# A change to a kernel

A Trainium2 kernel in Tile. Each change is traced through the code before it is run; then its result is given, and at the end why.

## The inputs

From the reference program:

~~~python
D_MODEL = 1024
BATCH = 1
SEQ = 256
DEPTH = 2
DEEPNORM_ALPHA = (2.0 * DEPTH) ** 0.25
DEEPNORM_BETA = (8.0 * DEPTH) ** -0.25
LN_EPS = 1e-5
N_ATTN_HEADS = 8
REL_BUCKETS = 32
REL_MAX_DIST = 2048
A_HEADS = 8
A_HEAD_DIM = D_MODEL // 16
A_WIDTH = A_HEADS * A_HEAD_DIM
A_PATTERNS = ((128, 1), (512, 4), (2048, 16))
A_BLOCK = 128
B_HEADS = 4
B_HEAD_DIM = D_MODEL // 8
B_WIDTH = B_HEADS * B_HEAD_DIM
B_CHUNK = 128
B_CONV = 4
AB_AQ = 0
AB_AK = AB_AQ + A_WIDTH
AB_AV = AB_AK + A_WIDTH
AB_BQ = AB_AV + A_WIDTH
AB_BK = AB_BQ + B_WIDTH
AB_BV = AB_BK + B_WIDTH
AB_BO = AB_BV + B_WIDTH
AB_BI = AB_BO + B_WIDTH
AB_BF = AB_BI + B_HEADS
AB_PROJ = AB_BF + B_HEADS
AB_MIX = A_WIDTH + B_WIDTH
C_HEADS = 8
C_GROUPS = 2
C_HPG = C_HEADS // C_GROUPS
C_HEAD_DIM = D_MODEL // 8
C_WIDTH = C_HEADS * C_HEAD_DIM
CMP_BLOCK = 32
CMP_STRIDE = 16
CMP_HIDDEN = 256
SLC_BLOCK = 64
SLC_TOP_N = 16
WIN = 512
C_QBLOCK = 64
C_OFF_KV = C_WIDTH
C_PROJ = C_OFF_GATE + 3 * C_HEADS
CHUNK = 64
def setup_inputs(seed=0):
    out = dict(first_inputs(seed))
    for name, value in second_inputs(seed + 1).items():
        if name != "x":
            out[name + "_2"] = value
    return out
def setup_inputs(seed=0):
    import zlib
    import numpy as np
    out = dict(_drawn_inputs(seed))
    spreads = {}
    factors = {'rel_bias': 4.0,
     'ab_head_norm': 6.595,
     'c_gate_b': 8.0,
     'c_cmp_pos': 3.538,
     'moe_br_g': 6.474,
     'moe_br_e': 8.0,
     'b_gate_2': 4.577,
     'gla_norm_g_2': 7.397,
     'sgu_ln_g_2': 7.342,
     'sgu_ln_b_2': 8.0,
     'sgu_b_2': 7.096}
    for name, (base, spread) in spreads.items():
        noise = np.random.default_rng([zlib.crc32(name.encode()), seed]).standard_normal(out[name].shape)
        drawn = base * np.exp(spread * noise) if base else spread * noise
        out[name] = jnp.asarray(drawn.astype(out[name].dtype))
    for name, factor in factors.items():
        out[name] = (out[name] * factor).astype(out[name].dtype)
    return out
~~~

## The kernel

This version passes the check below. Parts that the changes do not touch are left out, as marked.

~~~python
import math
from contextlib import ExitStack
import numpy as np
import concourse.bacc as _bacc
import concourse.bass as bass
import concourse.tile as _tile
from concourse import mybir
from concourse._compat import with_exitstack
from concourse.bass_utils import run_bass_kernel_spmd
F32 = mybir.dt.float32
F32R = mybir.dt.float32r
F16 = mybir.dt.float16
I32 = mybir.dt.int32
U32 = mybir.dt.uint32
U8 = mybir.dt.uint8
AF = mybir.ActivationFunctionType
OP = mybir.AluOpType
AX = mybir.AxisListType
PSUM = bass.MemoryType.PSUM
DRAM = bass.MemoryType.DRAM
P = 128
T = 256
D = 1024
KD = 8
EPS = 1e-5
ALPHA = 4.0 ** 0.25
NEG = -1.0e30
N_NATIVE = 10
N_AHEAD = 20
G_EARLY = 2
WQ_ENGS = lambda nc: (nc.gpsimd,)
G_MODES = (2, 0, 2, 1)
class Ctx:
    pass
def f32(ap):
    return ap.bitcast(F32)
def load_w(K, src, first=0):
    r = [None, None]
    for h in (first, 1 - first):
        r[h] = K.ring.tile([P, 2048], F32, name="w", tag="w")
        K.nc.sync.dma_start(r[h], src[:, h * 2048:(h + 1) * 2048])
    return r
def load_wk(K, src, first=0):
    return [w.rearrange("p (k c) -> p k c", k=4) for w in load_w(K, src, first)]
def split(K, srcs, shape, eng=None):
    eng = eng or K.nc.vector
    wh = K.spl.tile([P] + list(shape), F32R, name="wh", tag="wh")
    wl = K.spl.tile([P] + list(shape), F32R, name="wl", tag="wl")
    n = shape[0] // len(srcs)
    for i, src in enumerate(srcs):
        s = slice(i * n, (i + 1) * n)
        K.nc.scalar.copy(wh[:, s], src)
        eng.tensor_sub(wl[:, s], src, f32(wh[:, s]))
    return wh, wl
def proj_x(K, xh, xl, w, ncg, evac, engs=(None,)):
    nc = K.nc
    for cg in range(ncg):
        wh, wl = split(K, [v[:, :, cg * P:(cg + 1) * P] for v in w], [KD, P],
                       engs[cg % len(engs)])
        ps = K.ps.tile([P, T], F32, name="px", tag="ps")
        for k in range(KD):
            nc.tensor.matmul(ps, wh[:, k], xh[:, k], start=(k == 0), stop=False)
            nc.tensor.matmul(ps, wh[:, k], xl[:, k], start=False, stop=False)
        for k in range(KD):
            nc.tensor.matmul(ps, wl[:, k], xh[:, k], start=False, stop=(k == KD - 1))
        evac(cg, ps)
def mm_t(K, ps, xh, xl, w, n, order=(0, 2, 4, 6)):
    nc = K.nc
    for k0 in order:
        first, last = k0 == order[0], k0 == order[-1]
        wh, wl = split(K, [w[k0 // 4][:, k0 % 4:k0 % 4 + 2]], [2, n])
        for t in range(2):
# ... lines 73 to 76 left out
            for k in range(k0, k0 + 2):
                nc.tensor.matmul(ps[t], xh[:, k, tt], wl[:, k - k0], start=False,
                                 stop=last and k == k0 + 1)
def proj_t(K, xh, xl, w, n, evac):
    ps = [K.ps.tile([P, n], F32, name=f"pt{t}", tag="ps") for t in range(2)]
    mm_t(K, ps, xh, xl, w, n)
    for t in range(2):
        evac(t, ps[t])
def proj_small(K, xh, xl, w, n, ps):
    nc = K.nc
    wh, wl = split(K, [w], [KD, n])
    for k in range(KD):
        nc.tensor.matmul(ps, wh[:, k], xh[:, k], start=(k == 0), stop=False)
        nc.tensor.matmul(ps, wh[:, k], xl[:, k], start=False, stop=False)
    for k in range(KD):
        nc.tensor.matmul(ps, wl[:, k], xh[:, k], start=False, stop=(k == KD - 1))
def out_proj(K, yh, yl, src, order=(0, 2, 4, 6)):
    nc = K.nc
    ps = []
    for n in range(2):
        w = load_wk(K, src[n], order[0] // 4)
        ps.append([K.ps.tile([P, 512], F32, name=f"po{n}{t}", tag="ps") for t in range(2)])
# ... lines 99 to 111 left out
def rstd_of(K, var, n, nm):
    r = K.small.tile([P, n], F32, name="rs" + nm, tag="rs" + nm)
    K.nc.vector.tensor_scalar_add(r, var, EPS)
    K.nc.gpsimd.tensor_tensor(r, r, K.mhalf[:, :n], OP.pow)
    return r
def ln_core(K, z, t, width=1024):
    nc = K.nc
    nb = width // 512
    st = K.small.tile([P, nb, 6], F32, name="bst", tag=f"bst{nb}")
    for b in range(nb):
        nc.vector.bn_stats(st[:, b], z[:, b * 512:(b + 1) * 512])
    mv = K.small.tile([P, 2], F32, name="bmv", tag="bmv")
    nc.vector.bn_aggr(mv, st)
    r = rstd_of(K, mv[:, 1:2], 1, "ln")
    nmr = K.small.tile([P, 1], F32, name="nmr", tag="nmr")
    nc.vector.scalar_tensor_tensor(nmr, mv[:, 0:1], -1.0, r, op0=OP.mult, op1=OP.mult)
    return r, nmr
def make_xt(K, h, x32=None):
    nc = K.nc
    xh = K.xt.tile([P, KD, T], F32R, name="xh", tag="xh")
    xl = K.xt.tile([P, KD, T], F32R, name="xl", tag="xl")
    for t in range(2):
        tt = slice(t * P, (t + 1) * P)
        for k in range(0, KD, 4):
            pool = K.pa if (k // 4 + t) % 2 else K.psu
            ps = pool.tile([P, 4, P], F32, name="pxt", tag="pa" if pool is K.pa else "psu")
            for j in range(4):
# ... lines 139 to 144 left out
def layer_norm(K, z, gi, need_xt=True, x32=None):
    nc = K.nc
    gb, bb = K.affine(gi)
    for t in range(2):
        st = K.small.tile([P, 2, 6], F32, name="bst", tag="bst2")
        for b in range(2):
            nc.vector.bn_stats(st[:, b], z[:, t, b * 512:(b + 1) * 512])
        mv = K.small.tile([P, 2], F32, name="bmv", tag="bmv")
# ... lines 153 to 155 left out
        for b in range(2):
            bs = slice(b * 512, (b + 1) * 512)
            nc.vector.scalar_tensor_tensor(z[:, t, bs], z[:, t, bs], r, bb[:, bs], op0=OP.mult, op1=OP.add)
    return z, make_xt(K, z, x32) if need_xt else None
def mixer_ab(K, xh, xl, load_consts):
    nc = K.nc
    with ExitStack() as c:
        pool = c.enter_context(K.tc.tile_pool(name="mab", bufs=1))
        wk = c.enter_context(K.tc.tile_pool(name="mabw", bufs=2))
        yh = K.yt.tile([P, KD, T], F32R, name="yh", tag="yh")
        yl = K.yt.tile([P, KD, T], F32R, name="yl", tag="yl")
        wg = K.ring.tile([P, 2048], F32, name="w", tag="w").rearrange("p (k c) -> p k c", c=64)[:, 0:KD]
        nc.sync.dma_start(wg, K.A["ab_wg"])
        gbias = pool.tile([64, 1], F32, name="gbias")
        nc.sync.dma_start(gbias, K.A["ab_gb"])
        cw = pool.tile([P, 8, 4], F32, name="cw")
# ... lines 172 to 174 left out
        pg = K.ps.tile([64, T], F32, name="pg", tag="ps")
        proj_small(K, xh, xl, wg, 64, pg)
        gi = pool.tile([4, T], F32, name="gi")
        gf = pool.tile([4, T], F32, name="gf")
        nc.scalar.activation(gi, pg[0:4], AF.Identity, bias=gbias[0:4])
        nc.scalar.activation(gf, pg[32:36], AF.Identity, bias=gbias[32:36])
        e = pool.tile([4, T], F32, name="ge")
# ... lines 182 to 189 left out
        M = pool.tile([4, T], F32, name="gM")
        r = gi
        sc = pool.tile([4, T], F32, name="gsc")
        em = pool.tile([4, T], F32, name="gem")
        m1 = pool.tile([4, 1], F32, name="gm1")
        for ch in range(2):
            s = slice(ch * P, (ch + 1) * P)
            nc.vector.tensor_tensor_scan(b[:, s], ls[:, s], ls[:, s], 0.0, op0=OP.add, op1=OP.bypass)
            nc.vector.tensor_sub(r[:, s], gi[:, s], b[:, s])
            nc.vector.tensor_tensor_scan(M[:, s], r[:, s], r[:, s], 0.0 if ch == 0 else m1,
                                         op0=OP.max, op1=OP.max)
            if ch == 0:
# ... lines 202 to 205 left out
        cols = pool.tile([P, 2, 12], F32, name="gcols")
        for ch in range(2):
            s = slice(ch * P, (ch + 1) * P)
            pc = K.pa.tile([P, 12], F32, name="pc", tag="pa")
            nc.tensor.transpose(pc[:, 0:4], r[:, s], K.ident[0:4, 0:4])
            nc.tensor.transpose(pc[:, 4:8], em[:, s], K.ident[0:4, 0:4])
            if ch == 1:
                nc.tensor.transpose(pc[:, 8:12], sc[:, s], K.ident[0:4, 0:4])
                nc.vector.tensor_copy(cols[:, ch], pc)
            else:
                nc.vector.tensor_copy(cols[:, ch, 0:8], pc[:, 0:8])
        bqk = K.ring.tile([P, 2048], F32, name="w", tag="w").rearrange("p (h t) -> p h t", t=T)
        def conv(c2, w):
            def evac(cg, ps):
                g = c2 * 4 + cg
                xp = wk.tile([P, T + 3], F32, name="xp", bufs=1)
                nc.vector.memset(xp[:, 0:3], 0.0)
                nc.scalar.copy(xp[:, 3:], ps)
                ac = wk.tile([P, T], F32, name="ac")
                nc.vector.tensor_scalar_mul(ac, xp[:, 0:T], cw[:, g, 0:1])
                for j in range(1, 4):
                    nc.vector.scalar_tensor_tensor(ac, xp[:, j:j + T], cw[:, g, j:j + 1], ac,
                                                   op0=OP.mult, op1=OP.add)
                nc.scalar.activation(bqk[:, g], ac, AF.Silu)
            proj_x(K, xh, xl, w, 4, evac)
        conv(0, wq)
        qT = pool.tile([P, 4, T], F32, name="aqT")
        kT = pool.tile([P, 4, T], F32, name="akT")
        av = pool.tile([P, 2, 512], F32, name="av")
# ... lines 235 to 238 left out
        hg = pool.tile([P, 512], F32, name="hg")
        nc.sync.dma_start(hg, K.A["ab_hg"].to_broadcast([P, 512]))
        bias = K.ring.tile([P, 2048], F32, name="w", tag="w").rearrange("p (h t) -> p h t", t=T)
        nc.sync.dma_start(bias, K.A["biasraw"])
        nc.vector.tensor_add(bias, bias, K.c_mab.unsqueeze(1).to_broadcast([P, 8, T]))
        PT = pool.tile([P, 2, 4, P], F32, name="gPT")
        wkc = pool.tile([P, 4], F32, name="gwk")
        for h in range(4):
            pm = K.pa.tile([P, T], F32, name="pm", tag="pa")
# ... lines 248 to 251 left out
            nm = wk.tile([P, 1], F32, name="wnm")
            nc.vector.tensor_sub(nm, cols[:, 0, h:h + 1], pm[:, 127:128])
            nc.scalar.activation(wkc[:, h:h + 1], nm, AF.Exp)
        bv = pool.tile([P, 2, 4, 130], F32, name="bv")
# ... lines 256 to 260 left out
        ktok = pool.tile([P, 4, P], F32, name="ktok")
        pk = K.pa.tile([P, 4, P], F32, name="pk", tag="pa")
# ... lines 263 to 265 left out
        Cst = pool.tile([P, 4, 130], F32, name="Cst")
        for h in range(4):
            vw = wk.tile([P, 130], F32, name="vw")
            nc.vector.tensor_scalar_mul(vw, bv[:, 0, h], wkc[:, h:h + 1])
            pC = K.pa.tile([P, 130], F32, name="pC", tag="pa")
            nc.tensor.matmul(pC, ktok[:, h], vw, start=True, stop=True)
            nc.scalar.copy(Cst[:, h], pC)
        qs = pool.tile([P, 4, P], F32, name="qs")
        pq = K.pa.tile([P, 4, P], F32, name="pqs", tag="pa")
# ... lines 275 to 277 left out
        hs = pool.tile([P, 2, 4, P], F32, name="hs")
        for ch in range(2):
            s = slice(ch * P, (ch + 1) * P)
            pS = K.pa.tile([P, 4, P], F32, name="pS", tag="pa")
            for h in range(4):
                nc.tensor.matmul(pS[:, h], bqk[:, 4 + h, s], bqk[:, h, s], start=True, stop=True)
            SP = wk.tile([P, 4, P], F32, name="SP", bufs=1)
            nc.vector.scalar_tensor_tensor(SP, pS, scale, PT[:, ch], op0=OP.mult, op1=OP.mult)
            den = wk.tile([P, 4], F32, name="den")
            st = wk.tile([P, 4, 6], F32, name="hst")
            mv = wk.tile([P, 4, 2], F32, name="hmv")
            pn = [K.psu.tile([P, 2, 130], F32, name="pn", tag="psu") for _ in range(2)]
# ... lines 290 to 301 left out
            var = wk.tile([P, 4], F32, name="hvar")
# ... lines 303 to 313 left out
        def attention(hpp):
            PTs = []
            for i in range(2):
                q = slice(64 * i, 64 * i + 64)
                PTa = wk.tile([P, 2, 2, T], F32, name="PTa")
                PTs.append(PTa)
                for t in range(2):
                    nk = P * (t + 1)
                    tt = slice(t * P, (t + 1) * P)
                    ps = K.psu.tile([P, 2, nk], F32, name="pl", tag="psu")
# ... lines 324 to 326 left out
                    s = wk.tile([P, 2, nk], F32, name="sl", tag=f"sl{t}", bufs=3)
                    softmax_rows(K, wk, s, ps, bias[:, 4 * hpp + i:4 * hpp + i + 3:2, T - nk:], 2)
                    pt = K.pa.tile([P, 2, t + 1, P], F32, name="ptr", tag="pa")
# ... lines 330 to 333 left out
            for a in range(2):
                hp = 2 * hpp + a
                po = K.pa.tile([P, T], F32, name="po", tag="pa")
# ... lines 337 to 345 left out
        def gated():
            bo = pool.tile([P, 2, 512], F32, name="bo")
            w = load_wk(K, K.A["ab_w"][6])
            proj_t(K, xh, xl, w, 512, lambda t, ps: nc.scalar.activation(bo[:, t], ps, AF.Sigmoid))
            for ch in range(2):
# ... lines 351 to 354 left out
                py = K.ps.tile([P, 4, P], F32, name="py", tag="ps")
# ... lines 356 to 363 left out
def softmax_rows(K, wk, s, ps, bias, n, gate=None):
    nc = K.nc
    nc.vector.tensor_add(s, ps, bias)
    nm = wk.tile([P, n], F32, name="nm", tag=f"nm{n}")
    sm = wk.tile([P, n], F32, name="sm", tag=f"sm{n}")
# ... lines 369 to 376 left out
def mixer_c(K, xh, xl):
    nc, A = K.nc, K.A
    with ExitStack() as c:
        pool = c.enter_context(K.tc.tile_pool(name="mc", bufs=1))
        wk = c.enter_context(K.tc.tile_pool(name="mcw", bufs=2))
        yh = K.yt.tile([P, KD, T], F32R, name="yh", tag="yh")
        yl = K.yt.tile([P, KD, T], F32R, name="yl", tag="yl")
        def sm(shape, name, dt=F32):
            return pool.tile([P] + list(shape), dt, name=name)
# ... lines 386 to 398 left out
        gb = pool.tile([24, 1], F32, name="gbc")
        nc.sync.dma_start(gb, A["c_gb"])
        wg = K.ring.tile([P, 2048], F32, name="w", tag="w")[:, 0:192].rearrange("p (k c) -> p k c", c=24)
        nc.sync.dma_start(wg, A["c_wg"])
        gt = sm([2, 24], "gt")
        pg = K.ps.tile([24, T], F32, name="pgc", tag="ps")
        proj_small(K, xh, xl, wg, 24, pg)
        gT = pool.tile([24, T], F32, name="gT")
        nc.scalar.activation(gT, pg, AF.Sigmoid, bias=gb)
        pgt = K.pa.tile([P, 2, 24], F32, name="pgt", tag="pa")
# ... lines 409 to 412 left out
        def q_proj(b):
            w = load_wk(K, A["c_w"][b])
            proj_x(K, xh, xl, w, 4, lambda cg, ps: nc.scalar.mul(qT[:, 4 * b + cg], ps, P ** -0.5))
# ... lines 416 to 429 left out
        for kd in range(2):
# ... lines 431 to 437 left out
            ph = K.ps.tile([P, T], F32, name="ph", tag="ps")
            for b in range(4):
                w1 = K.ring.tile([P, 2048], F32, name="w", tag="w")
                nc.sync.dma_start(w1, A["c_w1"][kd, b])
                w1 = w1.rearrange("p (c n) -> p c n", c=8)
                for j in range(8):
                    q = 32 * (j % 4)
                    nc.tensor.matmul(ph[q:q + 32], tp[:, 8 * b + j], w1[:, j],
                                     start=(b == 0 and j < 4), stop=(b == 3 and j >= 4))
            part = wk.tile([P, T], F32, name="part", bufs=1)
            nc.scalar.copy(part, ph)
            for cc in range(2):
                pq = K.ps.tile([P, 32], F32, name="pq", tag="ps")
                nc.tensor.matmul(pq, part[:, cc * P:(cc + 1) * P], K.c_qsum, start=True, stop=True)
                nc.scalar.activation(hid[:, kd, cc], pq, AF.Gelu_apprx_tanh)
        pk = K.ps.tile([P, 32], F32, name="pkc", tag="ps")
# ... lines 454 to 462 left out
        pv = K.ps.tile([P, 2, P], F32, name="pvc", tag="ps")
# ... lines 464 to 468 left out
        def scores(h):
            g = h // 4
            PTa = wk.tile([P, 2, 2, T], F32, name="PTa", bufs=3)
            for t in range(2):
                nk = P * (t + 1)
                tt = slice(t * P, (t + 1) * P)
                ps = K.psu.tile([P, 2, nk], F32, name="pl", tag="psu")
                for b in range(2):
                    nc.tensor.matmul(ps[:, b], qT[:, h, tt], kT[:, b, g, 0:nk], start=True, stop=True)
                s = wk.tile([P, 2, nk], F32, name="sl", tag=f"sl{t}", bufs=3)
                softmax_rows(K, wk, s, ps, bias[:, h, T - nk:].unsqueeze(1).to_broadcast([P, 2, nk]), 2,
                             gt[:, t, 8 + h:17 + h:8])
                pt = K.pa.tile([P, 2, t + 1, P], F32, name="ptr", tag="pa")
                for b in range(2):
                    for kt in range(t + 1):
                        nc.tensor.transpose(pt[:, b, kt], s[:, b, kt * P:(kt + 1) * P], K.ident)
                nc.scalar.copy(PTa[:, :, 0:t + 1, tt], pt)
            return PTa
        def mix(h, PTa):
            g, j = h // 4, h % 4
            po = K.ps.tile([P, T], F32, name="po", tag="ps")
            r = slice(32 * j, 32 * j + 32)
            for b in range(2):
                e = slice(g * P, (g + 1) * P)
                nc.tensor.matmul(po, v[:, 0, b, e], PTa[:, b, 0], start=(b == 0), stop=False)
                nc.tensor.matmul(po[:, P:], v[:, 1, b, e], PTa[:, b, 1, P:], start=False, stop=False)
            nc.tensor.matmul(po, vc[r, g], pcT[r, g], start=False, stop=True)
            nc.scalar.copy(yh[:, h], po)
            nc.vector.tensor_sub(yl[:, h], po, f32(yh[:, h]))
        pcT = sm([2, T], "pcT")
        def compressed(g):
            for t in range(2):
                tt = slice(t * P, (t + 1) * P)
                ps = K.ps.tile([P, 4, 16], F32, name="plc", tag="ps")
# ... lines 503 to 505 left out
                s = wk.tile([P, 4, 16], F32, name="slc")
                nc.vector.tensor_add(s, ps, cb[:, t, 4 * g:4 * g + 4])
                mx = wk.tile([P, 4], F32, name="mxc")
# ... lines 509 to 516 left out
                pc = wk.tile([P, 4, 32], F32, name="pc")
                nc.vector.memset(pc[:, :, 16:32], 0.0)
                nc.vector.tensor_mul(pc[:, :, 0:16], s, mx.unsqueeze(2).to_broadcast([P, 4, 16]))
                pt = K.pa.tile([P, P], F32, name="ptc", tag="pa")
# ... lines 521 to 530 left out
MORE = 8
TURNS = (2, 4, 6, 8, 10, 12, 13, 14)
def moe(K, l, xh, xl):
    nc, A, tc = K.nc, K.A, K.tc
    with ExitStack() as c:
        mp = c.enter_context(tc.tile_pool(name="moe", bufs=1))
        mw = c.enter_context(tc.tile_pool(name="moew", bufs=2))
        more = c.enter_context(tc.tile_pool(name="more", bufs=MORE))
        turn = [0]
        def page():
            turn[0] += 1
            if turn[0] % 15 in TURNS:
                return more.tile([P, 2048], F32, name="wm")
            return K.ring.tile([P, 2048], F32, name="w", tag="w")
        def sm(shape, name, dt=F32):
            return mp.tile([P] + list(shape), dt, name=name)
        wr = K.ring.tile([P, 2048], F32, name="w", tag="w")[:, 0:160].rearrange("p (k c) -> p k c", c=20)
        nc.sync.dma_start(wr, A["moe_wr"][l])
        br = mp.tile([20, 1], F32, name="br")
        nc.sync.dma_start(br, A["moe_br"][l])
        pr = K.ps.tile([20, T], F32, name="pr", tag="ps")
        proj_small(K, xh, xl, wr, 20, pr)
        lgT = mp.tile([20, T], F32, name="lgT")
        nc.scalar.activation(lgT, pr, AF.Identity, bias=br)
        lg = sm([2, 20], "lg")
        plg = K.pa.tile([P, 2, 20], F32, name="plg2", tag="pa")
# ... lines 557 to 559 left out
        xth = [K.spl.tile([P, D], F32R, name="xth", tag="wh") for _ in range(2)]
        xtl = [K.spl.tile([P, D], F32R, name="xtl", tag="wl") for _ in range(2)]
# ... lines 562 to 614 left out
        pp = K.ps.tile([P, 3, 16], F32, name="pp", tag="ps")
# ... lines 616 to 633 left out
        nun = mp.tile([1, 1], I32, name="nun")
        nc.vector.tensor_copy(nun, ends[0:1, 15:16])
        def slots(first, name):
            v = sm([2, 16], "v" + name)
            ok = sm([2, 16], "ok" + name)
            base = K.c_e64 if first else beg
            for t in range(2):
                if first:
                    nc.vector.scalar_tensor_tensor(v[:, t], pos[:, t], 1.0, base, op0=OP.add, op1=OP.add)
                    nc.vector.tensor_scalar(ok[:, t], pos[:, t], 63.5, None, OP.is_le)
                else:
                    nc.vector.scalar_tensor_tensor(v[:, t], base, 64.0, pos[:, t], op0=OP.mult, op1=OP.add)
                    nc.vector.tensor_scalar_add(v[:, t], v[:, t], -63.0)
                    nc.vector.tensor_scalar(ok[:, t], pos[:, t], 63.5, None, OP.is_ge)
            nc.vector.tensor_mul(v, v, ok)
            s = sm([2, 2], "s" + name)
            q = sm([2, 16], "q" + name)
            for k in range(2):
                nc.vector.tensor_mul(q, v, mk[:, k])
                nc.vector.tensor_reduce(s[:, k], q, AX.X, OP.add)
            nc.vector.tensor_scalar_add(s, s, -1.0)
            return s
        iota = sm([1024], "iota", F16)
        nc.gpsimd.iota(iota, pattern=[[1, 1024]], base=0, channel_multiplier=0,
                       allow_small_or_imprecise_dtypes=True)
        def dispatch(s, g):
            io = iota[:, g * T:(g + 1) * T]
            sel = K.spl.tile([P, 2, T], F32R, name="sel", tag="wh")
            for t in range(2):
                nc.vector.tensor_scalar(sel[:, t], io, s[:, 0, t:t + 1], None, OP.is_equal)
                nc.vector.scalar_tensor_tensor(sel[:, t], io, s[:, 1, t:t + 1], f32(sel[:, t]),
                                               op0=OP.is_equal, op1=OP.add)
            xc = K.xt.tile([P, KD, T], F32, name="xc", tag="xl" if g % 2 else "xh")
            for k in range(0, KD, 2):
                ps = K.psu.tile([P, 2, T], F32, name="pxc", tag="psu")
                for j in range(2):
                    dd = slice((k + j) * P, (k + j + 1) * P)
                    for t in range(2):
                        nc.tensor.matmul(ps[:, j], xth[t][:, dd], sel[:, t], start=(t == 0), stop=False)
                        nc.tensor.matmul(ps[:, j], xtl[t][:, dd], sel[:, t], start=False, stop=(t == 1))
                if k % 4:
                    nc.vector.tensor_copy(xc[:, k:k + 2], ps)
                else:
                    nc.scalar.copy(xc[:, k:k + 2], ps)
            sgt = mw.tile([P, 2, T], F32, name="sgt")
            for t in range(2):
                sgs = K.spl.tile([P, 2, T], F32, name="sg", tag="wl")
                for i in range(2):
                    nc.vector.tensor_scalar(sgs[:, i], io, s[:, i, t:t + 1], w[:, i, t:t + 1],
                                            op0=OP.is_equal, op1=OP.mult)
                nc.vector.tensor_add(sgs[:, 0], sgs[:, 0], sgs[:, 1])
                ps = K.pa.tile([P, 2, P], F32, name="psg", tag="pa")
                for q in range(2):
                    nc.tensor.transpose(ps[:, q], sgs[:, 0, q * P:(q + 1) * P], K.ident)
                nc.scalar.copy(sgt[:, :, t * P:(t + 1) * P], ps)
            return xc, sgt
        def pair(xc, c0, sel_t, load):
            gu = []
            for m in ("moe_wg", "moe_wu"):
                ps = K.ps.tile([P, 512], F32, name="p" + m, tag="ps")
                for h in range(2):
                    wt = [load(m, e, h).rearrange("p (k c) -> p k c", k=4) for e in range(2)]
                    for k in range(4):
                        for e in range(2):
                            cc = slice(64 * e, 64 * e + 64)
                            nc.tensor.matmul(ps[cc], xc[:, 4 * h + k, c0 + 64 * e:c0 + 64 * e + 64], wt[e][:, k],
                                             start=(h + k == 0), stop=(h == 1 and k == 3))
                gu.append(ps)
            hh = mw.tile([P, 512], F32, name="hh")
            nc.scalar.activation(hh, gu[0], AF.Silu)
            nc.vector.tensor_mul(hh, gu[1], hh)
            pt = K.pa.tile([P, 4, P], F32, name="pht", tag="pa")
            for k in range(4):
                nc.tensor.transpose(pt[:, k], hh[:, k * P:(k + 1) * P], K.ident)
            ht = mw.tile([P, 4, P], F32, name="ht")
            nc.scalar.copy(ht, pt)
            py = [K.ps.tile([P, 512], F32, name=f"py{n}", tag="ps") for n in range(2)]
            for h in range(2):
                wt = [load("moe_wd", e, h).rearrange("p (k c) -> p k c", k=2) for e in range(2)]
                for n in range(2):
                    for k in range(2):
                        for e in range(2):
                            cc = slice(64 * e, 64 * e + 64)
                            nc.tensor.matmul(py[n][cc], ht[:, 2 * h + k, cc],
                                             wt[e][:, k, n * 512:(n + 1) * 512],
                                             start=(h + k == 0), stop=(h == 1 and k == 1))
            y = mw.tile([P, 2, 512], F32, name="ysl", bufs=1)
            for n in range(2):
                nc.scalar.copy(y[:, n], py[n])
            for t in range(2):
                for n in range(2):
                    ps = K.ps.tile([P, 512], F32, name="psc", tag="ps")
                    nc.tensor.matmul(ps, sel_t[:, t * P:(t + 1) * P], y[:, n], start=True, stop=True)
                    hs = K.h[:, t, n * 512:(n + 1) * 512]
                    nc.vector.tensor_add(hs, hs, ps)
        sl = slots(True, "a")
        quarter = [dispatch(sl, 0)]
        for t in range(2):
            nc.vector.tensor_scalar_mul(K.h[:, t], K.h[:, t], ALPHA)
        for p in range(8):
            def load(m, e, h, p=p):
                wt = page()
                nc.sync.dma_start(wt, A[m][l, 2 * p + e, :, h * 2048:(h + 1) * 2048])
                return wt
            pair(quarter[p // 2][0], (p % 2) * P, quarter[p // 2][1][:, p % 2], load)
            if p % 2 == 0 and p < 6:
                quarter.append(dispatch(sl, p // 2 + 1))
        so = slots(False, "b")
        rows = sm([2, 8], "rows", U32)
        c1 = sm([8, 16], "c1")
        c2 = sm([8, 16], "c2")
# ... lines 745 to 751 left out
        for h in range(2):
            nc.vector.tensor_scalar(c2[:, 0, 0:8], eu, 256.0, float(l * 16 * 256 + h), op0=OP.mult, op1=OP.add)
            nc.vector.tensor_scalar(rows[:, h], c2[:, 0, 0:8], K.c_p2, None, OP.add)
        rv = nc.values_load(nun[0:1, 0:1], min_val=0, max_val=7,
                            skip_runtime_bounds_check_because="at most 512 / 64 - 1 units overflow")
        with tc.If(rv > 0):
            for j in range(4):
                with ExitStack() as ic:
                    if j:
                        ic.enter_context(tc.If(rv > 2 * j))
                    if j % 2 == 0:
                        xo, sgo = dispatch(so, j // 2)
                    def load(m, e, h, j=j):
                        wt = page()
                        u = 2 * j + e
                        nc.gpsimd.indirect_dma_start(
                            out=wt, out_offset=None, in_=A[m].rearrange("l e p (h c) -> (l e p h) c", h=2),
                            in_offset=bass.IndirectOffsetOnAxis(ap=rows[:, h, u:u + 1], axis=0))
                        return wt
                    pair(xo, (j % 2) * P, sgo[:, j % 2], load)
def mixer_g(K, l, xh, xl):
    nc, A = K.nc, K.A
    with ExitStack() as c:
        pool = c.enter_context(K.tc.tile_pool(name=f"mg{l}", bufs=1))
        wk = c.enter_context(K.tc.tile_pool(name=f"mgw{l}", bufs=2))
        yh = K.yt.tile([P, KD, T], F32R, name="yh", tag="yh")
        yl = K.yt.tile([P, KD, T], F32R, name="yl", tag="yl")
        def sm(shape, name, dt=F32, p=P):
            return pool.tile([p] + list(shape), dt, name=name)
# ... lines 781 to 784 left out
        wa = K.ring.tile([P, 2048], F32, name="w", tag="w")[:, 0:256].rearrange("p (k c) -> p k c", c=32)
        nc.sync.dma_start(wa, A["g_wa"][l])
        gn = sm([P], "gn")
        nc.sync.dma_start(gn, A["g_gn"][l].to_broadcast([P, P]))
        sl = sm([2, 512], "sln")
        nc.sync.dma_start(sl[:, 0], A["g_sln"][l, 0:1].to_broadcast([P, 512]))
        nc.sync.dma_start(sl[:, 1], A["g_sln"][l, 1:2].to_broadcast([P, 512]))
        ws = sm([4, P], "ws")
        nc.sync.dma_start(ws, A["g_ws"][l])
# ... lines 794 to 797 left out
        lf = wk.tile([P, 7, P], F32, name="lf", bufs=1)
        nc.sync.dma_start(lf, A["g_lm"])
        nc.vector.tensor_copy(lm, lf)
        pa = K.ps.tile([32, T], F32, name="pa", tag="ps")
# ... lines 802 to 805 left out
        for j in range(2):
            pl = K.ps.tile([P, T], F32, name="plg", tag="ps")
# ... lines 808 to 822 left out
        def evac(cg, ps):
            if cg < 2:
                nc.scalar.mul(qT[:, cg], ps, 0.125)
            else:
                nc.scalar.copy(kT[:, cg - 2], ps)
        proj_x(K, xh, xl, w, 4, evac)
# ... lines 829 to 834 left out
        at = [sm([2, 2, P], f"at{i}") for i in range(2)]
# ... lines 836 to 841 left out
        def scores(q, k, i):
            ps = K.pa.tile([P, 2, 2, P], F32, name="pga", tag="pa")
            r = slice(64 * i, 64 * i + 64)
            for t in range(2):
                for j in range(2):
                    tt = slice(t * P, (t + 1) * P)
                    nc.tensor.matmul(ps[:, t, j], k[r, j, tt], q[r, j, tt], start=True, stop=True)
            return ps
# ... lines 850 to 853 left out
        for lv in range(8):
            m = 1 << lv
            ee = wk.tile([P, 2, T], F32, name="ee")
            def halves(x):
                x = x.rearrange("p j t -> p (j t)").rearrange("p (n a m) -> p n a m", a=2, m=m)
                return x[:, :, 0], x[:, :, 1]
# ... lines 860 to 868 left out
            for i in range(2):
# ... lines 870 to 874 left out
                else:
                    ps = K.pa.tile([P, 2, P], F32, name="pgo", tag="pa")
# ... lines 877 to 883 left out
        for t in range(2):
            r, nmr = ln_core(K, vg[:, t], t, 512)
            nc.scalar.activation(vg[:, t], vg[:, t], AF.Identity, bias=nmr, scale=r)
            nc.vector.tensor_mul(vg[:, t], vg[:, t], sl[:, 0])
            nc.vector.tensor_add(vg[:, t], vg[:, t], sl[:, 1])
            ps = K.pa.tile([P, 4, P], F32, name="psv", tag="pa")
            for g in range(4):
# ... lines 891 to 896 left out
            py = K.pa.tile([P, 4, P], F32, name="py", tag="pa")
# ... lines 898 to 901 left out
        on = sm([2, 4, P], "on")
        for t in range(2):
            po = K.pa.tile([P, 4, P], F32, name="pgov", tag="pa")
# ... lines 905 to 910 left out
            ss = wk.tile([P, 4], F32, name="gss")
            jk = wk.tile([P, P], F32, name="gjk")
# ... lines 913 to 923 left out
        for t in range(2):
            nc.vector.tensor_mul(sr[:, t], sr[:, t], on[:, t])
            tt = slice(t * P, (t + 1) * P)
            py = K.pa.tile([P, 4, P], F32, name="py", tag="pa")
# ... lines 928 to 932 left out
NTOP = [16, 8, 5, 4, 3, 2, 2, 2] + [1] * 8
OFFS = [sum(NTOP[:i]) for i in range(16)]
NCAND = sum(NTOP)
TG = 16
NG = T // TG
def peer(K, l, xh, xl, x32, n_native, n_ahead):
    nc, A, tc = K.nc, K.A, K.tc
    NB = P // 2
    with ExitStack() as c:
        pa = c.enter_context(tc.tile_pool(name=f"pe{l}", bufs=1))
        hpool = c.enter_context(tc.tile_pool(name=f"peh{l}", bufs=n_ahead))
        dp = c.enter_context(tc.tile_pool(name=f"ped{l}", bufs=1, space=DRAM))
        gd = dp.tile([NG, P, P * TG], F32, name="gd")
        pick = pa.tile([P, 3, T], F32, name="pick")
        H = {}
        def u_phase(b):
            w = K.ring.tile([P, 2048], F32, name="w", tag="w")
            nc.sync.dma_start(w, A["p_u"][l, b])
            w = w.rearrange("p (b k e) -> p b k e", b=2, k=KD)
            ps = K.psu.tile([P, 2, T], F32, name="pH", tag="psu")
            for j in range(2):
                if b < n_native:
                    for k in range(KD):
                        nc.tensor.matmul(ps[:, j], w[:, j, k], x32[:, k], start=(k == 0), stop=(k == KD - 1))
                else:
                    wh, wl = split(K, [w[:, j]], [KD, P])
                    for k in range(KD):
# ... lines 960 to 963 left out
            H[b] = hpool.tile([P, 2, T], F32, name="H", tag="H")
            nc.scalar.activation(H[b], ps, AF.Gelu)
        G = {}
        def gates(grp, mode, pc):
            t0, q0 = 8 * grp, 8 * grp % TG
            if q0 == 0:
                G["st"] = pc.tile([P, P, TG], F32, name="st")
            st = G["st"]
            o1 = K.spl.tile([P, 8, P], F32, name="o1", tag="wh")
            o2 = K.spl.tile([P, 8, P], F32, name="o2", tag="wl")
# ... lines 974 to 977 left out
            for q in range(2):
                pool = K.ps if grp >= G_EARLY else K.pa
                ps = pool.tile([P, 4, P], F32, name="pG", tag="ps" if grp >= G_EARLY else "pa")
                for j in range(4 * q, 4 * q + 4):
                    i1, i2, g = (pick[:, n, t0 + j:t0 + j + 1] for n in range(3))
                    if mode < 2:
                        nc.gpsimd.tensor_scalar(o2[:, j], K.c_i128, i2, None, OP.is_equal)
                    if mode > 0:
                        nc.vector.tensor_scalar(o1[:, j], K.c_i128, i1, g, op0=OP.is_equal, op1=OP.mult)
                    else:
                        nc.scalar.activation(o1[:, j], K.c_i128, AF.Abs, bias=i1, scale=-1.0)
                        nc.scalar.activation(o1[:, j], o1[:, j], AF.Relu, bias=g, scale=-2.0)
# ... lines 990 to 993 left out
        with tc.tile_pool(name=f"peb{l}", bufs=1) as pb, tc.tile_pool(name=f"pebw{l}", bufs=1) as pw, \
                tc.tile_pool(name=f"pec{l}", bufs=2) as pc:
            kT = pb.tile([P, 2, P], F32, name="kT")
            nc.sync.dma_start(kT, A["p_k"][l])
            S = [K.ring.tile([P, 2048], F32, name="w", tag="w").rearrange("p (f n) -> p f n", n=P)
                 for _ in range(2)]
            for ch in range(4):
                w = load_wk(K, A["p_wq"][l, ch])
                ps = [K.pa.tile([P, 4, P], F32, name=f"pss{t}", tag="pa") for t in range(2)]
                def evac(cg, pq):
                    qT = pw.tile([P, T], F32, name="pqT", bufs=4)
                    nc.scalar.copy(qT, pq)
                    for t in range(2):
                        nc.tensor.matmul(ps[t][:, cg], qT[:, t * P:(t + 1) * P], kT[:, cg % 2],
                                         start=True, stop=True)
# ... lines 1009 to 1011 left out
            V = pb.tile([P, 2, 2, 8, 16], F32, name="V")
            I = pb.tile([P, 2, 2, 8, 16], U32, name="I")
            IF = pb.tile([P, 2, 2, 8, 16], F32, name="IF")
            def top16(src, v, i):
                nc.vector.max(v[:, 0:8], src)
                nc.vector.max_index(i[:, 0:8], v[:, 0:8], src)
                nc.vector.match_replace(src, v[:, 0:8], src, -3.0e38)
                nc.vector.max(v[:, 8:16], src)
                nc.vector.max_index(i[:, 8:16], v[:, 8:16], src)
            for t in range(2):
# ... lines 1022 to 1025 left out
                cand = pw.tile([P, 8, NCAND], F32, name="cand")
                for r in range(9):
                    o, n = OFFS[r], NTOP[r]
                    if r < 8:
                        nc.vector.tensor_add(cand[:, :, o:o + n], V[:, t, 1, :, 0:n],
                                             V[:, t, 0, :, r:r + 1].to_broadcast([P, 8, n]))
                    else:
                        nc.vector.tensor_add(cand[:, :, o:o + 8], V[:, t, 0, :, 8:16],
                                             V[:, t, 1, :, 0:1].to_broadcast([P, 8, 8]))
                sc = pw.tile([P, 8, 16], F32, name="sc")
                po = pw.tile([P, 8, 16], U32, name="po")
                for h in range(8):
                    top16(cand[:, h], sc[:, h], po[:, h])
                pf = pw.tile([P, 8, 16], F32, name="pf")
                nc.vector.tensor_copy(pf, po)
                g = pw.tile([P, 8, 16], F32, name="pg")
                sg = pw.tile([P, 8], F32, name="psg")
# ... lines 1043 to 1047 left out
                d1 = pw.tile([P, 8, 15], F32, name="d1")
# ... lines 1049 to 1051 left out
                d2 = pw.tile([P, 8, 15], F32, name="d2")
                nc.vector.tensor_sub(d2, IF[:, t, 1, :, 1:16], IF[:, t, 1, :, 0:15])
                def steps(rank, thr, d, out, first):
                    for hh in range(2):
                        hs = slice(4 * hh, 4 * hh + 4)
                        q = pw.tile([P, 64, 15], F32, name="q15")
                        nc.vector.tensor_tensor(q, thr.unsqueeze(1).to_broadcast([P, 64, 15]),
                                                rank[:, hs].rearrange("p h k -> p (h k)").unsqueeze(2)
                                                .to_broadcast([P, 64, 15]), OP.is_le)
                        q4 = q.rearrange("p (h k) r -> p h k r", h=4)
                        nc.vector.tensor_mul(q4, q4, d[:, hs].unsqueeze(2).to_broadcast([P, 4, 16, 15]))
                        nc.vector.tensor_reduce(out[:, hs], q4, AX.X, OP.add)
                i1 = pw.tile([P, 8, 16], F32, name="i1")
                i2 = pw.tile([P, 8, 16], F32, name="i2")
                steps(pf, K.c_offs, d1, i1, None)
                f0 = pw.tile([P, 8], F32, name="f0")
                nc.vector.tensor_scalar_mul(f0, IF[:, t, 0, :, 0], 64.0)
                nc.vector.tensor_add(i1, i1, f0.unsqueeze(2).to_broadcast([P, 8, 16]))
                ii = pw.tile([P, 8, 16], I32, name="ii")
                im = pw.tile([P, 8, 16], I32, name="im")
# ... lines 1072 to 1079 left out
                pp = K.pa.tile([P, 3, P], F32, name="ppk", tag="pa")
# ... lines 1081 to 1090 left out
        with tc.tile_pool(name=f"pev{l}", bufs=2) as pv:
            acc = [[K.ps.tile([P, 512], F32, name=f"acc{t}{n}", tag="ps") for n in range(2)] for t in range(2)]
            for b in range(NB):
                if b % 4 == 0:
                    gt = pv.tile([P, NG, 8 * TG], F32, name="gt")
                    nc.sync.dma_start(gt, gd[:, :, b * 2 * TG:(b + 4) * 2 * TG].rearrange("g p c -> p g c"))
                w = K.ring.tile([P, 2048], F32, name="w", tag="w")
# ... lines 1098 to 1103 left out
                ah = pv.tile([P, 2, T], F32R, name="ah")
                al = pv.tile([P, 2, T], F32R, name="al")
                nc.scalar.copy(ah, a)
                nc.vector.tensor_sub(al, a, f32(ah))
                for j in range(2):
                    vh, vl = split(K, [w[:, j * D:(j + 1) * D]], [D])
                    first, last = b + j == 0, b == NB - 1 and j == 1
                    for t in range(2):
                        tt = slice(t * P, (t + 1) * P)
# ... lines 1113 to 1123 left out
def np32(a):
    return np.ascontiguousarray(np.asarray(a), dtype=np.float32)
def lay_w(w, n=512):
    w = np32(w)
    N = w.shape[1]
    return np.ascontiguousarray(
        w.reshape(KD, P, N // n, n).transpose(2, 1, 0, 3)).reshape(N // n, P, KD * n)
def lay_rows(a):
    return np.ascontiguousarray(a.reshape(2, P, -1).transpose(1, 0, 2))
def cols_of(v):
    return np.ascontiguousarray(np32(v).reshape(-1, P).T)
def buckets():
    n = np.arange(256)
    nf = np.maximum(n, 1).astype(np.float32)
    large = 16 + (np.log(nf / np.float32(16)) / np.float32(math.log(2048 / 16))
                  * np.float32(16)).astype(np.int32)
    return np.where(n < 16, n, np.minimum(large, 31))
def const_table():
# ... lines 1142 to 1158 left out
    c["iota"] = np.tile(np.arange(16), (P, 1))
    c["e64"] = np.tile(64 * np.arange(16), (P, 1))
    c["qsum"] = np.tile(np.eye(32), (4, 1))
    c["i128"] = np.tile(np.arange(P), (P, 1))
    c["ntop"] = np.tile(np.array(NTOP[:15]), (P, 1))
    c["offs"] = np.tile(np.array(OFFS[1:]), (P, 1))
    c["p2"] = 2 * np.arange(P)[:, None]
    return c
def prepare(I):
    A = {}
# ... lines 1169 to 1193 left out
    for l in range(2):
        aff.append((np32(I["ln1_g_2"])[l], np32(I["ln1_b_2"])[l]))
        aff.append((np32(I["ln2_g_2"])[l], np32(I["ln2_b_2"])[l]))
    A["affR"] = np.stack([np.stack([g, b]) for g, b in aff])
    w = np32(I["c_w_in"])[0]
# ... lines 1199 to 1218 left out
        A[k] = np.ascontiguousarray(v.reshape(2, 16, kk, P, -1).transpose(0, 1, 3, 2, 4)).reshape(2, 16, P, 4096)
# ... lines 1220 to 1249 left out
def tile_model(ctx, tc, A, out, stop=None, tap=None):
    nc = tc.nc
    K = Ctx()
    K.nc, K.tc, K.A = nc, tc, A
    cp = ctx.enter_context(tc.tile_pool(name="const", bufs=1))
    K.small = ctx.enter_context(tc.tile_pool(name="small", bufs=2))
    K.hp = ctx.enter_context(tc.tile_pool(name="hp", bufs=1))
    K.xt = ctx.enter_context(tc.tile_pool(name="xt", bufs=1))
    K.ring = ctx.enter_context(tc.tile_pool(name="ring", bufs=7))
    K.spl = ctx.enter_context(tc.tile_pool(name="spl", bufs=4))
    K.ps = ctx.enter_context(tc.tile_pool(name="ps", bufs=4, space=PSUM))
    K.pa = ctx.enter_context(tc.tile_pool(name="pa", bufs=2, space=PSUM))
    K.psu = ctx.enter_context(tc.tile_pool(name="psu", bufs=2, space=PSUM))
    K.h = K.hp.tile([P, 2, D], F32, name="h", tag="h")
    xin = K.ring.tile([P, 2048], F32, name="w", tag="w").rearrange("p (k t) -> p k t", t=T)
    nc.sync.dma_start(xin, A["xT"])
    ct = const_table()
    cst = cp.tile([P, sum(v.shape[1] for v in ct.values())], F32, name="cst")
# ... lines 1268 to 1271 left out
    K.ident = K.c_ident
    K.mhalf = cp.tile([P, 16], F32, name="mhalf")
    nc.vector.memset(K.mhalf, -0.5)
    def affine(i):
        gb = K.ring.tile([P, 2048], F32, name="w", tag="w").rearrange("p (a d) -> p a d", d=D)
        nc.sync.dma_start(gb[:, 0], A["affR"][i, 0:1].to_broadcast([P, D]))
        nc.sync.dma_start(gb[:, 1], A["affR"][i, 1:2].to_broadcast([P, D]))
        return gb[:, 0], gb[:, 1]
    K.affine = affine
    xh = K.xt.tile([P, KD, T], F32R, name="xh", tag="xh")
    xl = K.xt.tile([P, KD, T], F32R, name="xl", tag="xl")
# ... lines 1283 to 1285 left out
    def resid(ps):
        for t in range(2):
            for n in range(2):
                nc.vector.scalar_tensor_tensor(K.h[:, t, n * 512:(n + 1) * 512],
                                               K.h[:, t, n * 512:(n + 1) * 512], ALPHA, ps[n][t],
                                               op0=OP.mult, op1=OP.add)
    def done(name):
        if stop == name:
            nc.sync.dma_start(out, K.h)
            return True
        return False
    with tc.tile_pool(name="yt0", bufs=1) as K.yt:
# ... lines 1298 to 1300 left out
    K.h, (xh, xl) = layer_norm(K, K.h, 0)
# ... lines 1302 to 1304 left out
    K.h, (xh, xl) = layer_norm(K, K.h, 1)
    if done("h0b"):
        return
    with tc.tile_pool(name="yt1", bufs=1) as K.yt:
# ... lines 1309 to 1311 left out
    K.h, (xh, xl) = layer_norm(K, K.h, 2)
# ... lines 1313 to 1315 left out
    K.h, _ = layer_norm(K, K.h, 3, need_xt=False)
    if done("h1b"):
        return
    K.h, (xh, xl) = layer_norm(K, K.h, 4)
    if done("hin"):
        return
    for l in range(2):
        with tc.tile_pool(name=f"yg{l}", bufs=1) as K.yt:
# ... lines 1324 to 1326 left out
        with tc.tile_pool(name=f"x32{l}", bufs=1) as xp:
            x32 = xp.tile([P, KD, T], F32, name="x32f")
# ... lines 1329 to 1332 left out
        K.h, xs = layer_norm(K, K.h, 6 + 2 * l, need_xt=(l == 0))
# ... lines 1334 to 1338 left out
def build(nc, A, stop=None):
    aps = {n: nc.dram_tensor(n, a.shape, mybir.dt.from_np(a.dtype), kind="ExternalInput").ap()
           for n, a in A.items()}
    out = nc.dram_tensor("out", (P, 2, D), F32, kind="ExternalOutput").ap()
    with _tile.TileContext(nc) as tc:
        tile_model(tc, aps, out, stop)
def kernel(**I):
    A = prepare(I)
    nc = _bacc.Bacc("TRN2", target_bir_lowering=False, num_devices=1)
    build(nc, A)
    r = run_bass_kernel_spmd(nc, [A], core_ids=[0])
    o = np.asarray(r.results[0]["out"])
    return np.ascontiguousarray(o.transpose(1, 0, 2)).reshape(1, T, D)
~~~

## The check

Each version is built for the chip and then run in the instruction-level simulator with its race detector on. The run must end, and the outputs must be finite and agree with the reference within bounds. A version can fail by a data race, a semaphore race, a deadlock, NaN or inf, wrong values, a read of memory that it has not written, or a refusal by the build. The simulator fills memory that was never written with NaN and refuses most reads of bytes that still belong to an earlier tile. Tile gives a tile its slot at its first write; tiles of one tag take their slots in the order in which the code first writes them, while other ready work may be reordered; a deadlock over slots is found when the kernel is built. The race detector takes semaphore waits and drains, with what follows from them, as order. Queue order serves between TensorE's matmuls and transposes, except in the row-tile case below; on another engine it does not order a compute instruction's write after an earlier compute instruction's read, whatever the distance. It also counts as data races, when nothing orders them, two engines on one PSUM bank and 32-partition quadrant, reads included; two matmuls from different row tiles of one tiling mode into one bank and quadrant; and two Pool instructions in which different Q7 cores both read or both write the same 16 partitions, the cores being counted from each operand's start partition. A wait on an engine's compute instruction covers its earlier compute instructions. Most reads of SBUF or PSUM bytes last written under another tensor's name are refused, padding included.

## Change 1, to the kernel above

~~~diff
--- before.py
+++ after.py
@@ -529,6 +529,7 @@
             mix(h, scores(h))
     return yh, yl
 MORE = 8
+OVER = 7
 TURNS = (2, 4, 6, 8, 10, 12, 13, 14)
 def moe(K, l, xh, xl):
     nc, A, tc = K.nc, K.A, K.tc
@@ -656,14 +657,14 @@
         iota = sm([1024], "iota", F16)
         nc.gpsimd.iota(iota, pattern=[[1, 1024]], base=0, channel_multiplier=0,
                        allow_small_or_imprecise_dtypes=True)
-        def dispatch(s, g):
+        def dispatch(s, g, tag="xh"):
             io = iota[:, g * T:(g + 1) * T]
             sel = K.spl.tile([P, 2, T], F32R, name="sel", tag="wh")
             for t in range(2):
                 nc.vector.tensor_scalar(sel[:, t], io, s[:, 0, t:t + 1], None, OP.is_equal)
                 nc.vector.scalar_tensor_tensor(sel[:, t], io, s[:, 1, t:t + 1], f32(sel[:, t]),
                                                op0=OP.is_equal, op1=OP.add)
-            xc = K.xt.tile([P, KD, T], F32, name="xc", tag="xl" if g % 2 else "xh")
+            xc = K.xt.tile([P, KD, T], F32, name="xc", tag=tag)
             for k in range(0, KD, 2):
                 ps = K.psu.tile([P, 2, T], F32, name="pxc", tag="psu")
                 for j in range(2):
@@ -730,14 +731,6 @@
         quarter = [dispatch(sl, 0)]
         for t in range(2):
             nc.vector.tensor_scalar_mul(K.h[:, t], K.h[:, t], ALPHA)
-        for p in range(8):
-            def load(m, e, h, p=p):
-                wt = page()
-                nc.sync.dma_start(wt, A[m][l, 2 * p + e, :, h * 2048:(h + 1) * 2048])
-                return wt
-            pair(quarter[p // 2][0], (p % 2) * P, quarter[p // 2][1][:, p % 2], load)
-            if p % 2 == 0 and p < 6:
-                quarter.append(dispatch(sl, p // 2 + 1))
         so = slots(False, "b")
         rows = sm([2, 8], "rows", U32)
         c1 = sm([8, 16], "c1")
@@ -754,21 +747,32 @@
             nc.vector.tensor_scalar(rows[:, h], c2[:, 0, 0:8], K.c_p2, None, OP.add)
         rv = nc.values_load(nun[0:1, 0:1], min_val=0, max_val=7,
                             skip_runtime_bounds_check_because="at most 512 / 64 - 1 units overflow")
-        with tc.If(rv > 0):
-            for j in range(4):
-                with ExitStack() as ic:
-                    if j:
-                        ic.enter_context(tc.If(rv > 2 * j))
-                    if j % 2 == 0:
-                        xo, sgo = dispatch(so, j // 2)
-                    def load(m, e, h, j=j):
-                        wt = page()
-                        u = 2 * j + e
-                        nc.gpsimd.indirect_dma_start(
-                            out=wt, out_offset=None, in_=A[m].rearrange("l e p (h c) -> (l e p h) c", h=2),
-                            in_offset=bass.IndirectOffsetOnAxis(ap=rows[:, h, u:u + 1], axis=0))
-                        return wt
-                    pair(xo, (j % 2) * P, sgo[:, j % 2], load)
+        def overflow():
+            with tc.If(rv > 0):
+                for j in range(4):
+                    with ExitStack() as ic:
+                        if j:
+                            ic.enter_context(tc.If(rv > 2 * j))
+                        if j % 2 == 0:
+                            xo, sgo = dispatch(so, j // 2)
+                        def load(m, e, h, j=j):
+                            wt = page()
+                            u = 2 * j + e
+                            nc.gpsimd.indirect_dma_start(
+                                out=wt, out_offset=None, in_=A[m].rearrange("l e p (h c) -> (l e p h) c", h=2),
+                                in_offset=bass.IndirectOffsetOnAxis(ap=rows[:, h, u:u + 1], axis=0))
+                            return wt
+                        pair(xo, (j % 2) * P, sgo[:, j % 2], load)
+        for p in range(8):
+            def load(m, e, h, p=p):
+                wt = page()
+                nc.sync.dma_start(wt, A[m][l, 2 * p + e, :, h * 2048:(h + 1) * 2048])
+                return wt
+            pair(quarter[p // 2][0], (p % 2) * P, quarter[p // 2][1][:, p % 2], load)
+            if p % 2 == 0 and p < 6:
+                quarter.append(dispatch(sl, p // 2 + 1, "xh" if p % 4 else "xl"))
+            if p == OVER:
+                overflow()
 def mixer_g(K, l, xh, xl):
     nc, A = K.nc, K.A
     with ExitStack() as c:
~~~

### Trace

1. The hunks in order.
 - `OVER = 7` is a new constant.
 - `dispatch` takes `tag="xh"`, and `xc` is taken from `K.xt` (one buffer per tag) with that tag instead of from the parity of `g`.
 - The `for p in range(8)` loop leaves its place after the ALPHA scaling.
 - `so = slots(False, "b")`, `rows`, `c1`, `c2` and `rv = nc.values_load(...)` now come before that loop in program order.
 - The conditional part becomes `overflow()`, which calls `dispatch(so, j // 2)` with the default tag.
 - The `p` loop returns below, with `"xh" if p % 4 else "xl"` and `if p == OVER: overflow()`.

2. Tags of the main quarters. Quarter 0 takes the default, "xh". At p=0, `p % 4` is 0, so quarter 1 takes "xl". At p=2 it is 2, so quarter 2 takes "xh". At p=4 it is 0, so quarter 3 takes "xl". The guard `p < 6` stops p=6. The old parity rule gave xh, xl, xh, xl, which is the same list.

3. Is a live quarter overwritten in the main loop? Pair p reads `quarter[p // 2]`. Quarter 2 is written after pair 2 in the xh slot, and quarter 0 there was last read by pair 1. Quarter 3 is written after pair 4 in xl, and quarter 1 there was last read by pair 3. Every earlier reader precedes the new writer in the code, so each slot can be released without waiting on later work.

4. Where does `overflow()` run? `OVER` is 7 and p ends at 7, so it is called once, after `pair` for p=7 and at the end of `moe`. That is its former position relative to all eight pairs. The `page()` counter therefore hands out the same sequence: each pair makes 12 calls, 96 by the end of p=7, and the overflow continues from 97 as before. Ring and `more` allocation orders do not move. The PSUM tags (`ps`, `pa`, `psu`), `sgt`, `hh`, `ht`, `ysl` and the `wh`/`wl` tiles also keep their first-write order, as the printed moved lines take none of these.

5. Overflow tags. At j=0, `dispatch(so, 0)` writes xh. Its previous holder is quarter 2, last read by pair 5, so it is free. At j=1 the same `xo` is read. At j=2, `dispatch(so, 1)` writes xh again, where the old code used xl. Is the first `xo` still needed? Its readers are the `pair` calls of j=0 and j=1, both earlier in the code. At j=2 the name `xo` is rebound to the new tile, and j=2 and j=3 read only that one. With one buffer the second writer must wait for the j=1 matmuls, which precede it, so the cost is overlap and not correctness.

6. Could that wait inside nested conditionals be a deadlock? The j=1 pair sits in `tc.If(rv > 2)` and the second write in `tc.If(rv > 4)`. An If is scheduled as one unit, and both pairs update `K.h` through `nc.vector.tensor_add(hs, hs, ps)`, so the j=1 unit stays ahead of j=2. A release depends on the tile's accessors, the last of which is in the j=1 unit. Slot reuse across these nested units already exists: `ysl` has `bufs=1` and is rewritten in every j. The difference is that `xo` of j=0 is first written directly in the outer If and last read in a nested one. If its release were held until the outer If ends, the second `xo` would starve; but a release that depends on the accessors becomes ready before j=2. No printed line creates a cycle, though this is the least certain spot.

7. If rv is between 1 and 4, the j=2 unit is skipped and xh keeps the first `xo`. If rv is 0, xh keeps quarter 2. A later `make_xt` takes fresh xh and xl tiles; its body is partly left out, but its printed head allocates both for writing. No printed line reads xh across the If under a stale name.

8. Moved reads. `slots(False, "b")` reads `beg`, `pos` and `mk`. The first call, `slots(True, "a")`, already stood before the loop and reads `pos` and `mk` there. `beg` is bound as the closure's base, and its defining lines are in the left-out parts of `moe`. None of the printed loop lines writes `beg`, `pos`, `mk`, `ends` or `nun`: the loop writes pages, `xc`, `sgt`, `sel`, `sg`, `hh`, `ht`, `ysl`, PSUM and `K.h`. Names are distinct ("vb", "okb", "sb", "qb"), so no one-buffer slot is contested with the "a" call.

9. They keep their place after `c1` and `c2`. The printed producers do not depend on the pairs. `rows` is written by `nc.vector.tensor_scalar(rows[:, h], c2[:, 0, 0:8], K.c_p2, None, OP.add)` before any indirect DMA uses it; Tile tracks that dependency and supplies the semaphore wait.

10. `rv`. `nun` is written by `nc.vector.tensor_copy(nun, ends[0:1, 15:16])` well before the load. The value is now held across eight fully unrolled pairs instead of being used at once. The printed loop has no register write or dynamic loop between, and bounds 0 to 7 are unchanged. It ties up a register for longer; nothing printed shows pressure from others.

11. Python scope. In `overflow`, `xo` and `sgo` are locals set at j=0 before j=1 uses them. `load` is redefined locally with `j=j`, while the outer `load` has `p=p`. `rv`, `so`, `rows`, `page`, `pair`, `A` and `tc` are closed over and defined before the call. No name is unbound.

12. Engine and memory rules. The moved Vector operations keep their operands, shapes and dtypes. Their new neighbours are the ALPHA scaling of `K.h` and the first pair's Vector work on other tiles. `xc` keeps shape [128, 8, 256] F32, 8192 bytes per partition, as do the existing F32R xh and xl tiles, so neither tag grows. The row-tile situation of `pair`'s matmuls is untouched: K is 128, and the two 64-column halves are in different quadrants. PSUM bank use is unchanged.

13. Weighing. The effective change is that index preparation and the register load come earlier, and the second overflow group shares xh with the first. The riskiest access is the second `xo` write under `rv > 4`; it is closed by its only earlier readers being `pair(xo, (j % 2) * P, sgo[:, j % 2], load)` at j=0 and j=1, ahead of it in code. A slot deadlock there is the remaining doubt, possible but unsupported by the lines. The forecast is that the version passes.

Verdict before the run: it passes the check (chance of passing: 85 in 100).

### Result

The version passed the check.

## Why change 1 passed

A near version deadlocked:

~~~text
DeadlockException: Deadlock detected!
Tile sgt_2645 (needed by I-2598, BassTileConditionalBlock from kernel.py::751) is waiting for a slot of tag 'sgt' (without tag= or offset=, a tile's tag is its name) of pool 'moew' (bufs=2); only 1 of that tag's slots is held (by sgt_2480), but this control-flow block can't start until as many are free as its body uses.
If the tiles on a line above must be live at the same time, raise bufs= for their tag or give some of them another tag.
  line 1352, in kernel: build(nc, A)
  line 1347, in build: with _tile.TileContext(nc) as tc:
~~~

From that version to this one:

~~~diff
--- before.py
+++ after.py
@@ -530,5 +530,5 @@
     return yh, yl
 MORE = 8
-OVER = 5
+OVER = 7
 TURNS = (2, 4, 6, 8, 10, 12, 13, 14)
 def moe(K, l, xh, xl):
@@ -658,5 +658,5 @@
         nc.gpsimd.iota(iota, pattern=[[1, 1024]], base=0, channel_multiplier=0,
                        allow_small_or_imprecise_dtypes=True)
-        def dispatch(s, g):
+        def dispatch(s, g, tag="xh"):
             io = iota[:, g * T:(g + 1) * T]
             sel = K.spl.tile([P, 2, T], F32R, name="sel", tag="wh")
@@ -665,5 +665,5 @@
                 nc.vector.scalar_tensor_tensor(sel[:, t], io, s[:, 1, t:t + 1], f32(sel[:, t]),
                                                op0=OP.is_equal, op1=OP.add)
-            xc = K.xt.tile([P, KD, T], F32, name="xc", tag="xl" if g % 2 else "xh")
+            xc = K.xt.tile([P, KD, T], F32, name="xc", tag=tag)
             for k in range(0, KD, 2):
                 ps = K.psu.tile([P, 2, T], F32, name="pxc", tag="psu")
@@ -771,5 +771,5 @@
             pair(quarter[p // 2][0], (p % 2) * P, quarter[p // 2][1][:, p % 2], load)
             if p % 2 == 0 and p < 6:
-                quarter.append(dispatch(sl, p // 2 + 1))
+                quarter.append(dispatch(sl, p // 2 + 1, "xh" if p % 4 else "xl"))
             if p == OVER:
                 overflow()
~~~

The easiest place to break is the start of the conditional block. The near version's message states the rule: a control-flow block can't start until as many slots are free "as its body uses". The body calls `dispatch(so, j // 2)` at j=0 and j=2, so it takes two `sgt` tiles, and pool `moew` has bufs=2; both must be free.

With `OVER = 5` the block stood after pair 5. Quarter 3, dispatched at p=4, is read by pairs 6 and 7, which come after the block, so one `sgt` slot stayed held. The message names `sgt_2480` as the holder, likely quarter 3's. The pairs after the block and the block then waited on each other.

`OVER = 7` puts `if p == OVER:` after pair 7, the last reader of quarter 3, so both slots can come free. The kernel before the change was safe for the same reason: its block followed the whole loop.

The two `xo` tiles now share the one-buffer "xh". Quarter 2, its previous holder, was last read by pair 5, and the first `xo` by pair j=1. The build accepted two such tiles with one slot, so the block's need is likely capped at the tag's bufs.

On a chip. No chip run of this version is shown, and a pass in the simulator leaves that open.

The trace in hindsight. Step 4 decided it: the call comes once, after pair 7, where the block stood before. It did not count the two `sgt` slots that the block needs at its start, and step 6 looked for a deadlock only over the second `xo`.

Step 4 is false in "the printed moved lines take none of these": the moved `p` loop and `overflow()` take those tags through `dispatch` and `pair`; only the printed preparation lines brought ahead of the loop take none.

The result settles step 6's doubt over reusing xh in nested blocks, and step 10's over holding `rv` across eight pairs, for this build. Steps 8 and 9 rested on left-out lines for `beg` and `eu`. Tag "xh" for both overflow groups with `OVER = 5` is not run.

To carry over. When a Tile conditional block is moved among unrolled iterations, count for each tag the slots its body uses for new tiles against those still held by tiles that the block does not use and that are read after it, because the block needs the slots for its new tiles free before it starts.
